# A change to a kernel

A Trainium2 kernel in raw Bass. Each change is traced through the code before it is run; then its result is given, and at the end why.

## The inputs

From the reference program:

~~~python
D_MODEL = 1024
BATCH = 1
SEQ = 256
DEPTH = 1
D_MIX = D_MODEL
C_CONV = D_MIX // 4
C_POOL = D_MIX // 4
C_ATTN = D_MIX - C_CONV - C_POOL
DIFF_HEADS = 4
DIFF_HEAD_DIM = C_ATTN // (2 * DIFF_HEADS)
CONV_WIDTH = 31
POOL_WINDOWS = (2, 4, 8, 16)
POOL_GROUP = C_POOL // len(POOL_WINDOWS)
N_IN = 2 * C_CONV + C_POOL + 3 * C_ATTN
N_EXPERT_GROUPS = 4
EXPERTS_PER_GROUP = 4
N_EXPERTS = N_EXPERT_GROUPS * EXPERTS_PER_GROUP
D_EXPERT = D_MODEL // 4
MOE_TOP_K = 2
ATTN_BLOCK = 128
NORM_EPS = 1e-6
DEPTH_2 = 2
HEAD_DIM = 64
A_Q_HEADS = 8
A_KV_HEADS = 2
WINDOW = 128
B_HEADS = 8
WIN_ROWS = 8
WIN_COLS = 16
QCOLS = 16
KCOLS = QCOLS + WIN_COLS
C_Q_HEADS = 8
C_KV_HEADS = 2
A_Q = A_Q_HEADS * HEAD_DIM
A_KV = A_KV_HEADS * HEAD_DIM
B_W = B_HEADS * HEAD_DIM
C_Q = C_Q_HEADS * HEAD_DIM
C_KV = C_KV_HEADS * HEAD_DIM
BRANCH_WIDTH = A_Q
N_BRANCH = 3
IN_SIZES = (A_Q, A_KV, A_KV, B_W, B_W, B_W, C_Q, C_KV, C_KV, N_BRANCH * D_MODEL)
D_FF = 2816
META = 16
BLOCK = 128
def setup_inputs(seed=0):
    out = dict(first_inputs(seed))
    for name, value in second_inputs(seed + 1).items():
        if name != "x":
            out[name + "_2"] = value
    return out
def setup_inputs(seed=0):
    import zlib
    import numpy as np
    out = dict(_drawn_inputs(seed))
    spreads = {}
    factors = {'conv_b': 3.695,
     'conv_ln_g': 4.726,
     'conv_ln_b': 7.047,
     'conv_pw_b': 3.74,
     'pool_scale': 3.844,
     'q_norm_g': 4.844,
     'k_norm_g': 4.341,
     'router_g_b': 8.0,
     'router_e_b': 8.0,
     'ffn1_norm_2': 6.122,
     'mix_norm_2': 8.0,
     'sink_a_2': 8.0,
     'rpb_b_2': 6.469,
     'qnorm_c_2': 8.0,
     'knorm_c_2': 8.0,
     'ffn2_norm_2': 6.295,
     'final_norm_2': 2.726}
    for name, (base, spread) in spreads.items():
        noise = np.random.default_rng([zlib.crc32(name.encode()), seed]).standard_normal(out[name].shape)
        drawn = base * np.exp(spread * noise) if base else spread * noise
        out[name] = __import__('jax').numpy.asarray(drawn.astype(out[name].dtype))
    for name, factor in factors.items():
        out[name] = (out[name] * factor).astype(out[name].dtype)
    return out
~~~

## The kernel

This version passes the check below. Parts that the changes do not touch are left out, as marked.

~~~python
from contextlib import ExitStack
import numpy as np
import concourse.bass as bass
from concourse import mybir
F32 = mybir.dt.float32
F32R = mybir.dt.float32r
I32 = mybir.dt.int32
ALU = mybir.AluOpType
ACT = mybir.ActivationFunctionType
AX = mybir.AxisListType
P = 128
D = 1024
KD = D // P
SEQ = 256
# ... lines 15 to 144 left out
def build(nc, stream, xT, cols, mats, b1mats, rpbz, u_rows, out):
    with ExitStack() as ctx:
# ... lines 147 to 154 left out
        x_hi = sb("x_hi", [P, KD, L], F32R)
        x_lo = sb("x_lo", [P, KD, L], F32R)
# ... lines 157 to 172 left out
        PS = ctx.enter_context(nc.psum_tensor("PS", [P, 8, 512], F32))
# ... lines 174 to 178 left out
        zero = small[:, 1:2]
# ... lines 180 to 221 left out
        def router_cols(at, n):
            return S_f[:, 1664 + at:1664 + at + n]
        o1_groups = router_cols(40, 40).rearrange("p (t r x) -> p t (r x)", t=2, r=5)[:, :, 0:4]
        root_t = router_cols(408, 2)
        def swap_tile(k):
            return G[:, 10 + k, :]
        a_hi_f, a_lo_f, x_hi_f, x_lo_f = (a[:, :, :].rearrange("p a b -> p (a b)") for a in (a_hi, a_lo, x_hi, x_lo))
# ... lines 229 to 239 left out
        before, iota = PT[:, 1024:1024 + P], PT[:, 1024 + P:1024 + 3 * P]
# ... lines 241 to 255 left out
        x_hi_done, x_lo_done = sem("x_hi_done"), sem("x_lo_done")
# ... lines 257 to 302 left out
        x_turned, x_tok_done = sem("x_turned"), sem("x_tok_done")
        group_ready, ranked, member_ready = sem("group_ready"), sem("ranked"), sem("member_ready")
# ... lines 305 to 342 left out
        def raw_wait(engine, n):
# ... lines 344 to 346 left out
            elif n >= B1_CHUNKS:
                engine.wait_ge(raw_landed[n % RING], 16 * (n // RING + 1) - RAW_LESS)
            elif q % (2 * RING) < RING:
# ... lines 350 to 387 left out
        def _(sp):
            def load_x(i):
                sp.dma_start(h[:, 2 * i:2 * i + 2, :], xT[:, 2 * i:2 * i + 2, :]).then_inc(h_landed[i], 16)
            def load_half(n, part):
                at = part * HALF
                sp.dma_start(raw[:, n, at:at + HALF], stream[n][:, at:at + HALF])\
                  .then_inc(raw_landed[n] if part else half_landed[n], 16)
# ... lines 395 to 471 left out
        def _(act):
# ... lines 473 to 482 left out
            def norm_hi(v, m, o, n_tok=L):
                act.wait_ge(out_free, o + 1)
                act.activation(x_hi[:, m, 0:n_tok], h[:, m, 0:n_tok], ACT.Copy,
                               scale=col[:, bass.ds(C_G + v * KD + m, 1)]).then_inc(x_hi_done, 1)
# ... lines 487 to 517 left out
            def half_split_hi(n, part):
                act.wait_ge(raw_landed[n] if part else half_landed[n], 16)
                act.activation(w_hi[:, n, part * HALF:(part + 1) * HALF], raw[:, n, part * HALF:(part + 1) * HALF], ACT.Copy)\
                   .then_inc(hi_done if part else half_hi, 1)
            def x_split_hi(i):
                act.wait_ge(h_landed[i], 16)
                for m in (2 * i, 2 * i + 1):
                    act.activation(x_hi[:, m, :], h[:, m, :], ACT.Copy,
                                   scale=col[:, C_G + m:C_G + m + 1]).then_inc(x_hi_done, 1)
# ... lines 527 to 552 left out
            def exp1(hd):
                for m in range(2):
                    for qt in range(2):
                        k, e = (qt + 1) * P, 2 * m + qt
                        act.wait_ge(logits1_ready, 4 * hd + e + 1)
                        act.activation(B1S(hd, m, qt, k), B1S(hd, m, qt, k), ACT.Exp, scale=-1.0, bias=b1c(hd, e),
# ... lines 559 to 600 left out
                                   bias=col[:, C_PWB + i:C_PWB + i + 1]).then_inc(conv_hi, 1)
            def pool_mix_hi():
                act.wait_ge(pool_out, 1)
                for i in range(2):
                    act.activation(a_hi[:, 2 + i, 0:SEQ], pool_acc(i), ACT.Copy,
                                   scale=col[:, C_PS + i:C_PS + i + 1]).then_inc(pool_hi, 1)
            def h_square(m):
                act.wait_ge(out_free, m + 1)
                act.activation(squares[:, m, :], h[:, m, 0:SEQ], ACT.Square).then_inc(h_squared, 1)
            for c in range(IN1 + OUT1):
                if 0 < c <= IN1 and IN1_ORDER[c - 1][0] in "qk":
                    head_tile(c - 1)
                if c == 1:
                    half_split_hi(2, 0)
                    half_split_hi(2, 1)
                    for m in range(KD // 2 + 1, KD):
                        square_in(m)
                    split_hi(AHEAD, AHEAD)
                if c == 6:
                    act.wait_ge(lam_exp, 1)
                    act.activation(lam_e, lam_sum, ACT.Exp).then_inc(lam_exp, 1)
                if c == 7:
                    values_out(0)
                    exp1(0)
                if c in (8, 18):
                    if c == 18:
                        conv_mix_hi()
                    split_hi(c + AHEAD, (c + AHEAD) % RING)
                    exp1(1 if c == 8 else 3)
                    continue
                if c == 9:
                    probs1_out(0)
                    conv_gates(0)
                if c == 10:
                    probs1_out(1)
                    o_square(0)
                    conv_gates(1)
                if c == 11:
                    o_square(1)
                if c == 13:
                    conv_out()
                if c == 14:
                    head_mix_hi(0)
                    head_mix_hi(1)
                    conv_square()
                if c == 16:
                    conv_silu()
                if c == 17:
                    values_out(1)
                    exp1(2)
                if c == 20:
                    act.activation(small[:, 112:113], zero, ACT.Sqrt)
                    probs1_out(2)
                if c == 21:
                    probs1_out(3)
                    o_square(2)
                    pool_mix_hi()
                    o_square(3)
                if c == 22:
                    head_mix_hi(2)
                    head_mix_hi(3)
                if c == 0:
                    continue
                if c < IN1 + OUT1 - 4:
                    split_hi(c + AHEAD, (c + AHEAD) % RING)
                    continue
                j = c - (IN1 + OUT1 - 4)
                if j == 0:
                    split_hi(c + AHEAD, (c + AHEAD) % RING)
                if j == 3:
                    h_square(2 * j)
                    norm_hi(1, 2 * j, 2 * j)
                    h_square(2 * j + 1)
                    norm_hi(1, 2 * j + 1, 2 * j + 1)
                    continue
                norm_hi(1, 2 * j, 2 * j)
                h_square(2 * j)
                if 0 < j < 3:
                    split_hi(c + AHEAD, (c + AHEAD) % RING)
                norm_hi(1, 2 * j + 1, 2 * j + 1)
# ... lines 681 to 691 stand in the diff
                act.activation(x_tok[1][t].rearrange("p (k c) -> p k c", k=2), PS[:, b:b + 2, :], ACT.Copy).then_inc(x_tok_done, 1)
            def gathered_out(m):
                act.wait_ge(gathered_hi, m + 1)
                act.activation(xg_all[0][:, :, m, :], PS[:, 2 * m % 4, :].rearrange("p (b s) -> p b s", b=GROUPS), ACT.Copy)\
                   .then_inc(xg_hi_done, 1)
            gathered_out(0)
            act.wait_ge(router_centred, 1)
            act.activation(router_cols(196, 8), router_cols(196, 8), ACT.Exp).then_inc(router_exp, 1)
            for m in range(1, 4):
                gathered_out(m)
            act.wait_ge(router_centred, 2)
            act.activation(router_cols(204, 10), router_cols(204, 10), ACT.Exp).then_inc(router_exp, 1)
            gathered_out(4)
            split_hi(MOE0 + 2, (MOE0 + 2) % RING)
            for m in range(5, KD):
                gathered_out(m)
            split_hi(MOE0 + 3, (MOE0 + 3) % RING)
            act.activation(router_cols(420, 1), zero, ACT.Silu)
            def gate_unit(u):
                act.wait_ge(chunk_used, up_at(u) + UP_C)
                if u in (0, 4 * GROUPS):
                    act.wait_ge(slot_gates_ready, 1 if u == 0 else 2)
                if u >= 2:
                    act.wait_ge(mixed_done, u - 1)
                b, j = u // 4, u % 4
                act.activation(gated[u % 2], PS[:, u % 2, 0:EXP_W], ACT.Silu, scale=slot_gates[:, b, 0:1])
                act.activation(upped[u % 2], PS[:, u % 2, EXP_W:2 * EXP_W], ACT.Copy, scale=slot_gates[:, b, 1 + j:2 + j])\
                   .then_inc(upped_done, 1)
            def act_T_out(u):
                act.wait_ge(act_turned, u + 1)
                if u >= 2:
                    act.wait_ge(act_T_lo, u - 1)
                if 0 < u < UNITS - 1:
                    act.activation(turned_act[u % 2], PS[:, 4 + u % 2, 0:EXP_W], ACT.Copy)
                act.activation(act_T[0][u % 2], PS[:, 4 + u % 2, 0:EXP_W], ACT.Copy).then_inc(act_T_hi, 1)
            def last_y_out():
                act.wait_ge(chunk_used, down_at(UNITS - 1) + DOWN_C)
                for x in range(2):
                    act.activation(y_slot[0][BLOCKS - 1][:, 512 * x:512 * (x + 1)], PS[:, 6 + x, :], ACT.Copy).then_inc(y_hi_done, 1)
            def y_out(b):
                act.wait_ge(chunk_used, down_at(4 * b + 3) + DOWN_C)
                act.activation(y_slot[0][b].rearrange("p (k c) -> p k c", k=2), PS[:, 6:8, :], ACT.Copy).then_inc(y_hi_done, 1)
            def slot_tok_out(j):
                act.wait_ge(member_turned, j + 1)
                n = 1 if j == 2 else 2
                act.activation(slot_tok[:, 2 * j:2 * j + n, :], PS[:, 2 + j % 2, 0:n * SEQ].rearrange("p (b t) -> p b t", b=n),
                               ACT.Copy).then_inc(slot_tok_done, 1)
            def surplus_out():
                act.wait_ge(gathered_hi, KD + 1)
                act.activation(y_slot[0][GROUPS].rearrange("p (k c) -> p k c", k=2), PS[:, 2:4, :], ACT.Copy).then_inc(xg_hi_done, 1)
            for n, u, q in MOE_ORDER:
                if q == UP_C and u < UNITS - 1:
                    gate_unit(u + 1)
                if n == up_at(1):
                    gate_unit(0)
                if n == up_at(1) + 2:
                    act_T_out(0)
                if n == down_at(UNITS - 1):
                    act_T_out(UNITS - 1)
                if n > MOE0:
                    split_hi(n + AHEAD, (n + AHEAD) % RING)
                if q == 0 and u >= 2:
                    act_T_out(u - 1)
                if q == 0 and u >= 5 and u % 4 == 1:
                    y_out((u - 5) // 4)
                if u == 7 and q in (1, 3):
                    slot_tok_out(q // 2)
                if u == 8 and q == 1:
                    slot_tok_out(2)
                if u == 4 and q == 1:
                    surplus_out()
            last_y_out()
            for m in range(KD):
                norm_hi(2, m, OUT1 + m)
                act.activation(in_squares[:, m, :], h[:, m, :], ACT.Square).then_inc(x_squared, 1)
            def final_gain(m):
                act.wait_ge(out_free, OUTS - KD + m + 1)
                if m == KD - 2:
                    act.activation(small[:, 112:113], zero, ACT.Sqrt)
                if m == KD - 1:
                    act.activation(S_sb[:, 0, 0, 0:SEQ], h[:, m, 0:SEQ], ACT.Square).then_inc(h_squared, 1)
                act.activation(qk[:, m, 0:SEQ], h[:, m, 0:SEQ], ACT.Copy,
                               scale=col[:, C_G + 8 * KD + m:C_G + 8 * KD + m + 1]).then_inc(final_gained, 1)
            for l in range(LAYERS):
# ... lines 776 to 805 left out
                def exp_tile(p, b, qt):
# ... lines 807 to 809 left out
                    act.activation(tile, tile, ACT.Exp, scale=-1.0, bias=minp[:, i:i + 1],
# ... lines 811 to 814 left out
                def m_exp(m):
                    act.wait_ge(m_logits_ready, l * 3 + m + 1)
                    if m == 1:
                        act.activation(Sm[0:48, 0:64], Sm[0:48, 0:64], ACT.Exp).then_inc(m_exp_done, 1)
                        return
                    act.activation(Sm[:, 0:L], Sm[:, 0:L], ACT.Exp, scale=-1.0, bias=minm[:, 0:1],
                                   accum_out=summ[:, 0:1]).then_inc(m_exp_done, 1)
                    if m == 0:
                        act.activation(summ[:, 1:2], minm[:, 0:1], ACT.Exp,
# ... lines 824 to 843 left out
                for s in range(PAIRS + 1):
# ... lines 845 to 859 left out
                    if s < 4:
                        for b in range(2):
                            i = 4 * (s % 2) + 2 * b
                            act.activation(snkp[:, i:i + 2], minp[:, i:i + 2], ACT.Exp,
# ... lines 864 to 900 left out
        def _(pe):
# ... lines 902 to 935 left out
            def ffn_up(cb, slot0, ob, bk0, tiles, n_tok, v):
                def turn(c, o, first):
                    for s in range(4):
                        chunk8(c + s, (slot0 + s) % RING, o + s, (bk0 + s) % 4, n_tok, x_hi, x_lo,
                               (x_lo_done, v * KD) if first and s == 0 else None)
# ... lines 941 to 965 left out
            def in_chunk(c):
# ... lines 967 to 972 left out
                for kt in range(KD):
                    if c < HALVES and kt == KD // 2:
                        pe.wait_ge(lo_done, c + 1)
                    if c == 0:
                        pe.wait_ge(x_lo_done, kt + 1)
                    mm = product(PS[:, c % 2, 0:SEQ], c % RING, kt, x_hi[:, kt, 0:SEQ], x_lo[:, kt, 0:SEQ], kt == 0, kt == KD - 1)
# ... lines 979 to 1151 left out
                    pv1(3)
            pe.wait_ge(warm_ready, 1)
            for _ in range(7):
                pe.matmul(PS[:, 7, 0:SEQ], S_f[:, 0:P], S_f[:, P:P + SEQ], start=True, stop=True)
            for c in range(IN1):
                in_chunk(c)
                beside_in(c)
            def mix_ready(kt):
                if kt < 2:
                    pe.wait_ge(conv_lo, kt + 1)
                elif kt < 4:
                    pe.wait_ge(pool_lo, kt - 1)
                else:
                    pe.wait_ge(head_lo, kt - 3)
            for i in range(2):
                pe.wait_ge(in_free[i], IN1 // 2)
            for x, kt in enumerate(KEYS_A):
                n = IN1 + x
                pe.wait_ge(lo_done, n + 1)
                mix_ready(kt)
                for m in (2, 3, 6, 7, 0, 4, 1, 5):
                    if x == 0 and m < 2:
                        pe.wait_ge(misc_free[m], len(MISC) // 2)
                    mm = pe_out1(n, m, m, kt, x == 0 and m < 4, False)
                mm.then_inc(chunk_used, 1)
                beside_in(n)
            def router(k):
                pe.wait_ge(out_free, k + 1)
                for u in range(2):
                    pe.matmul(PS[:, 4, 32 * u:32 * u + 20], h[:, k, u * P:(u + 1) * P], router_w[:, k, :],
                              start=(k == 0 and u == 0), stop=(k == KD - 1), skip_group_check=True)
            pe.wait_ge(router_w_ready, 1)
            ROUTER_AT = {(2, 0): (0, 1), (2, 1): (2,), (3, 0): (3, 4), (3, 1): (5, 6)}
            def out1_part(j, m, xs):
                n = IN1 + 4 + j
                for x in xs:
                    mm = pe_out1(n, 4 * m + x, 2 * j + m, KEYS_B[x], False, x == 3)
                if xs[-1] == 3:
                    if m == 0:
                        mm.then_inc(out1_even, 1)
                    else:
                        mm.then_inc(chunk_used, 1)
            for j in range(2):
                pe.wait_ge(lo_done, IN1 + 4 + j + 1)
                for x in (0, 1):
                    if j == 0:
                        mix_ready(KEYS_B[x])
                for m in range(2):
                    out1_part(j, m, (0, 1))
                if j == 0:
                    o_turn(2)
                    o_turn(3)
            for x in (2, 3):
                mix_ready(KEYS_B[x])
            for j in range(KD // 2):
                if j >= 2:
                    pe.wait_ge(lo_done, IN1 + 4 + j + 1)
                for m in range(2):
                    if j >= 2:
                        pe.wait_ge(out_free, 2 * j + m - KD // 2 + 1)
                    out1_part(j, m, (2, 3) if j < 2 else (0, 1, 2, 3))
                    for k in ROUTER_AT.get((j, m), ()):
                        router(k)
            def x_turn(of, done, t, bk, first, last):
                for k in range(first, last):
                    if t == 0:
                        pe.wait_ge(done, KD + k + 1)
                    mm = pe.transpose(PS[:, bk + k // 4, k % 4 * P:(k % 4 + 1) * P], of[:, k, t * P:(t + 1) * P].bitcast(F32), ident)
                if last == KD:
                    mm.then_inc(x_turned, 1)
            def square_sum(b, of, last):
                for u in range(2):
                    mm = pe.matmul(PS[:, b, 64 + 2 * u:66 + 2 * u], of[:, u * P:(u + 1) * P], ones[:, 0:2], start=False, stop=last,
                                   skip_group_check=True)
                return mm
            b = aux_begin()
            x_turn(x_hi, x_hi_done, 0, 6, 0, 4)
            pe.wait_ge(squares_summed, 2)
            square_sum(b, acc[:, 0:SEQ], False)
            router(KD - 1)
            pe.wait_ge(h_squared, KD)
            aux_end(square_sum(b, squares[:, KD - 1, :], True))
            x_turn(x_hi, x_hi_done, 0, 6, 4, KD)
            x_turn(x_hi, x_hi_done, 1, 2, 0, KD)
            x_turn(x_lo, x_lo_done, 0, 0, 0, KD)
            pe.wait_ge(x_tok_done, 1)
            x_turn(x_lo, x_lo_done, 1, 6, 0, KD)
            pe.wait_ge(order_landed, 16)
            pe.wait_ge(group_ready, 1)
            pe.matmul(PS[:, 4, 0:8], before, o1_groups, start=True, stop=False, skip_group_check=True)
            pe.matmul(PS[:, 4, 4:8], ones, o1_groups[:, 0, :], start=False, stop=True, skip_group_check=True).then_inc(ranked, 1)
            def keep_busy(n, to):
                for _ in range(n):
# ... lines 1245 to 1253 stand in the diff
                        pe.wait_ge(member_ready, t + 1)
                        mm = pe.matmul(PS[:, (2 * m + part) % 4, :], x_tok[part][t][:, m * P:(m + 1) * P],
                                       member[:, t, :, :].rearrange("p g s -> p (g s)"), start=(t == 0), stop=(t == 1))
                    mm.then_inc(out, 1)
            def gates_to_slots():
                pe.wait_ge(gates_ready, 1)
                pe.wait_ge(xg_hi_done, KD)
                for b in range(GROUPS):
                    for t in range(2):
                        mm = pe.matmul(PS[:, 2, 8 * b:8 * b + 5], member[:, t, b, :].bitcast(F32), tok_gates[:, t, 0:5],
                                       start=(t == 0), stop=(t == 1), skip_group_check=True)
                mm.then_inc(slot_gates_out, 1)
            def surplus_gates():
                pe.wait_ge(xg_lo_done, KD)
                pe.wait_ge(member_ready, 4)
                for t in range(2):
                    mm = pe.matmul(PS[:, 3, 0:5], surplus[:, t, :].bitcast(F32), tok_gates[:, t, 0:5], start=(t == 0), stop=(t == 1),
                                   skip_group_check=True)
                for t in range(2):
                    mm = pe.matmul(PS[:, 3, 8:12], ones, o1_groups[:, t, :], start=(t == 0), stop=(t == 1), skip_group_check=True)
                mm.then_inc(slot_gates_out, 1)
            def member_turn(j):
                if j == 0:
                    pe.wait_ge(xg_hi_done, KD + 1)
                    pe.wait_ge(xg_lo_done, KD + 1)
                if j == 2:
                    pe.wait_ge(slot_tok_done, 1)
                for b in (2 * j, 2 * j + 1):
                    for t in range(2):
                        if b > GROUPS:
                            continue
                        of = surplus[:, t, :] if b == GROUPS else member[:, t, b, :]
                        mm = pe.transpose(PS[:, 2 + j % 2, b % 2 * SEQ + t * P:b % 2 * SEQ + (t + 1) * P], of.bitcast(F32), ident)
                mm.then_inc(member_turned, 1)
            def gather_surplus(part, out):
                pe.wait_ge(slot_gates_ready, 2)
                if part == 1:
                    pe.wait_ge(xg_hi_done, KD + 1)
                for m in range(KD):
                    for t in range(2):
                        mm = pe.matmul(PS[:, 2 + m // 4, m % 4 * P:(m % 4 + 1) * P], x_tok[part][t][:, m * P:(m + 1) * P], surplus[:, t, :],
                                       start=(t == 0), stop=(t == 1), skip_group_check=True)
                mm.then_inc(out, 1)
            def expert_product(to, hi, lo, slot, at, first, last):
                wh, wl = w_hi[:, slot, at:at + 512], w_lo[:, slot, at:at + 512]
                pe.matmul(to, hi, wh, start=first, stop=False, skip_group_check=True)
                pe.matmul(to, lo, wh, start=False, stop=False, skip_group_check=True)
                return pe.matmul(to, hi, wl, start=False, stop=last, skip_group_check=True)
            def unit_up(n, u, q):
                pe.wait_ge(lo_done, n + 1)
                if q == 0 and u >= 2:
                    pe.wait_ge(upped_done, u - 1)
                if q == 0 and u == 4 * GROUPS:
                    pe.wait_ge(xg_hi_done, KD + 1)
                    pe.wait_ge(xg_lo_done, KD + 1)
                for k in (2 * q, 2 * q + 1):
                    if u == 0:
                        pe.wait_ge(xg_hi_done, max(k + 1, KD - 1))
                        pe.wait_ge(xg_lo_done, k + 1)
                    mm = expert_product(PS[:, u % 2, :], xg[0][u // 4][:, k, :], xg[1][u // 4][:, k, :], n % RING, k % 2 * 512,
                                        k == 0, k == KD - 1)
                mm.then_inc(chunk_used, 1)
            def unit_turn(u):
                pe.wait_ge(mixed_done, u + 1)
                if u >= 2:
                    pe.wait_ge(act_T_hi, u - 1)
                for k in range(2):
                    mm = pe.transpose(PS[:, 4 + u % 2, k * P:(k + 1) * P], mixed[u % 2][:, k * P:(k + 1) * P], ident)
                mm.then_inc(act_turned, 1)
            def unit_down(n, u, k):
                pe.wait_ge(lo_done, n + 1)
                if k == 0:
                    pe.wait_ge(act_T_lo, u + 1)
                    if u % 4 == 0 and u > 0:
                        pe.wait_ge(y_lo_done, u // 4)
                for x in range(2):
                    mm = expert_product(PS[:, 6 + x, :], act_T[0][u % 2][:, k * P:(k + 1) * P], act_T[1][u % 2][:, k * P:(k + 1) * P],
                                        n % RING, 512 * x, u % 4 == 0 and k == 0, u % 4 == 3 and k == 1)
                mm.then_inc(chunk_used, 1)
            def scatter(m, blocks):
# ... lines 1334 to 1375 left out
            for l in range(LAYERS):
# ... lines 1377 to 1385 left out
                for t, (kind, i) in enumerate(QKV_ORDER):
                    chunk8(cb + (c + t), (sl + c + t) % RING, ob + (o + t), (bk + o + t) % 4, nt if kind[0] == "q" else L, x_hi, x_lo,
                           (x_lo_done, (l * 3 + 3) * KD) if t == 0 else None)
                    for what, i in QKV_EVENTS.get(t, []):
# ... lines 1390 to 1399 left out
                        elif what == "sumC":
# ... lines 1401 to 1495 left out
                def gate(j):
                    chunk8(cb + (c + j), (sl + c + j) % RING, ob + (o + j), j % 2, nt, x_hi, x_lo, lag=2)
# ... lines 1498 to 1572 left out
            keep_busy(1, PS[:, bank(OUTS - 4), 0:SEQ])
# ... lines 1574 to 1578 left out
            keep_busy(3, PS[:, bank(OUTS - 4), 0:SEQ])
# ... lines 1580 to 1586 left out
        def _(dve):
# ... lines 1588 to 1596 left out
            def norm_lo(v, m, n_tok=L):
                dve.wait_ge(x_hi_done, v * KD + (m + 1))
                dve.scalar_tensor_tensor(x_lo[:, m, 0:n_tok], h[:, m, 0:n_tok], col[:, bass.ds(C_G + v * KD + m, 1)],
                                         x_hi[:, m, 0:n_tok].bitcast(F32), ALU.mult, ALU.subtract).then_inc(x_lo_done, 1)
# ... lines 1601 to 1675 left out
            dve.memset(zero, 0.0).then_inc(setup_done, 1)
            dve.wait_ge(cols_landed, 16)
            def half_split_lo(n, part):
                at = part * HALF
                dve.wait_ge(hi_done if part else half_hi, n + 1)
                dve.tensor_tensor(w_lo[:, n, at:at + HALF], raw[:, n, at:at + HALF], w_hi[:, n, at:at + HALF].bitcast(F32),
                                  ALU.subtract).then_inc(lo_done if part else half_lo, 1)
# ... lines 1683 to 1901 left out
            LG = router_cols(0, 40).rearrange("p (r x) -> p r x", r=10)
            LGt = router_cols(0, 40).rearrange("p (t r x) -> p t r x", t=2, r=5)
            o1, o2, rest = (router_cols(40 + 40 * i, 40).rearrange("p (r x) -> p r x", r=10) for i in range(3))
            m1, m2, first = router_cols(160, 10), router_cols(170, 10), router_cols(180, 10)
            g_exp = router_cols(196, 8).rearrange("p (t x) -> p t x", t=2)
            diff = router_cols(204, 10)
            gp, den, w2 = router_cols(214, 2), router_cols(216, 10), router_cols(226, 10)
            gates = router_cols(236, 32).rearrange("p (t r x) -> p t r x", t=2, r=4)
            ms_t, rs_t, t0_t, t1_t = (router_cols(400 + 2 * i, 2) for i in range(4))
# ... lines 1911 to 1920 left out
            dve.scalar_tensor_tensor(router_cols(0, 20), PS[:, b, 0:20], rs_t[:, 0:1], col[:, C_RB:C_RB + 20], ALU.mult, ALU.add)
            dve.scalar_tensor_tensor(router_cols(20, 20), PS[:, b, 32:52], rs_t[:, 1:2], col[:, C_RB:C_RB + 20], ALU.mult, ALU.add)\
# ... lines 1923 to 1983 left out
            step(dve.tensor_tensor(gates, router_cols(120, 40).rearrange("p (t r x) -> p t r x", t=2, r=5)[:, :, 1:5, :],
                                   o1_groups.unsqueeze(3).to_broadcast([P, 2, 4, 4]), ALU.mult))
            step(dve.tensor_reduce(tok_gates[:, :, 1:5], router_cols(236, 32).rearrange("p (t r x) -> p t x r", t=2, r=4), AX.X, ALU.add))
# ... lines 1987 to 2050 left out
            for l in range(LAYERS):
# ... lines 2052 to 2063 left out
                for t, (kind, i) in enumerate(QKV_ORDER):
# ... lines 2065 to 2074 left out
                    elif kind == "v":
# ... lines 2076 to 2092 left out
                    for what, i in QKV_EVENTS.get(t, []):
# ... lines 2094 to 2102 left out
                        elif what == "sumC":
# ... lines 2104 to 2115 left out
                def logits_tile(p, b, qt):
# ... lines 2117 to 2120 left out
                    elif p < 8:
                        bias = biasB[:, b, qt, :]
                        init = 3.0e38
                    else:
                        bias = zero.to_broadcast([P, L])
# ... lines 2126 to 2136 left out
                def m_logits(m):
                    dve.wait_ge(m_scores_out, l * 3 + m + 1)
                    dve.tensor_copy(small[0:1, 92:93], small[0:1, 93:94])
                    if m != 1:
                        dve.tensor_tensor_reduce(Sm[:, 0:L], PS[:, 6, 0:L],
                                                 zero.to_broadcast([P, L]) if m else mat[:, M_MA + 2 * L:M_MA + 3 * L],
# ... lines 2143 to 2462 left out
def kernel(**inputs):
# ... lines 2464 to 2486 left out
        both = np.concatenate([a["w_gate"][0, e], a["w_up"][0, e]], axis=1).reshape(UP_C, 2, P, 2 * EXP_W)
# ... lines 2488 to 2495 left out
    for l in range(LAYERS):
# ... lines 2497 to 2500 left out
        for part in (ka, kc, qc[:, pairs], qa[:, pairs], va, vc, vb, kb, qb, gates):
            put_w(part)
# ... lines 2503 to 2563 left out
~~~

## The check

Each version is built for the chip and then run in the instruction-level simulator with its race detector on. The run must end, and the outputs must be finite and agree with the reference within bounds. A version can fail by a data race, a semaphore race, a deadlock, NaN or inf, wrong values, a read of memory that it has not written, or a refusal by the build. The simulator fills memory that was never written with NaN and refuses most reads of bytes that still belong to an earlier tile.

## Change 1, to the kernel above

~~~diff
--- before.py
+++ after.py
@@ -681,11 +681,12 @@
                 h_square(2 * j + 1)
             act.wait_ge(ms_ready, 1)
             act.activation(root_t, router_cols(400, 2), ACT.Sqrt).then_inc(ms_rooted, 1)
-            act.activation(router_cols(420, 1), zero, ACT.Exp)
             for t in range(2):
                 act.wait_ge(x_turned, t + 1)
                 b = 2 if t else 6
                 act.activation(x_tok[0][t].rearrange("p (k c) -> p k c", k=2), PS[:, b:b + 2, :], ACT.Copy).then_inc(x_tok_done, 1)
+                if t == 0:
+                    act.activation(router_cols(420, 1), zero, ACT.Exp)
             for t in range(2):
                 act.wait_ge(x_turned, 3 + t)
                 b = 6 if t else 0
@@ -1245,9 +1246,10 @@
                     pe.matmul(to, ones, h[:, 0, 0:SEQ], start=True, stop=True, skip_group_check=True)
             pe.wait_ge(x_tok_done, 2)
             keep_busy(3, PS[:, 2, 0:SEQ])
-            pe.wait_ge(x_tok_done, 4)
             for m in range(KD):
                 for part, out in ((0, gathered_hi), (1, gathered_lo)):
+                    if m == 0:
+                        pe.wait_ge(x_tok_done, 2 * part + 2)
                     if m >= 2:
                         pe.wait_ge((xg_hi_done, xg_lo_done)[part], m - 1)
                     for t in range(2):
~~~

### Trace

1. The diff, in order.
 - ACT hunk: the dummy `act.activation(router_cols(420, 1), zero, ACT.Exp)` moves from before the first `x_tok` loop to after its t = 0 copy. It touches one column of S_f and increments nothing.
 - PE hunk: `pe.wait_ge(x_tok_done, 4)` before the gather loop is removed. At m = 0 each part now waits for `2 * part + 2`: 2 for part 0 and 4 for part 1. It concerns PSUM banks 0 to 3, `x_tok[part][t]` and `x_tok_done`.

2. The moved Exp. Does it clobber a live column? It writes column 420. The printed neighbours are `root_t` at 408 to 409 and the `ms_t` to `t1_t` group at 400 to 407. The only other printed write of 420 is the later `Silu` dummy on ACT, and no printed line reads the value. `zero` is memset under `setup_done` long before, and ACT reads it in an earlier dummy. The t = 0 copy's increment is attached to that copy, so the Exp does not alter the count. A Copy ahead of the Exp needs no special table, since the Trainium skill's ScalarE page says that cheap functions are in every set. This hunk closes.

3. The counts of `x_tok_done`. ACT's first loop gives 1 (t = 0, banks 6 and 7 to `x_tok[0][0]`) and 2 (t = 1, banks 2 and 3 to `x_tok[0][1]`). The second loop waits `x_turned` 3 + t and gives 3 (t = 0, `b = 6 if t else 0`, banks 0 and 1 to `x_tok[1][0]`) and 4 (t = 1, banks 6 and 7 to `x_tok[1][1]`).

4. Are the operands ready? Part 0 reads `x_tok[0][0]` and `x_tok[0][1]`, complete at 2. Part 1 reads `x_tok[1]`, complete at 4. `member` is guarded by `member_ready` t + 1. As read-after-write the new thresholds are exact; at m = 1 and later PE has already passed 4.

5. Are the output banks free? Outputs go to `(2 * m + part) % 4`. At m = 0 part 0 it is bank 0, m = 0 part 1 bank 1, m = 1 banks 2 and 3, m = 2 bank 0 again behind `xg_hi_done` 1, and m = 7 banks 2 and 3 behind count 6. For m = 1, banks 2 and 3 were drained at count 2, and `keep_busy` writes bank 2 on the same PE after count 2. The m = 1 writes close.

6. Bank 0 at m = 0 part 0. Its last writer was `x_turn(x_lo, x_lo_done, 0, 0, 0, KD)`: k = 0 to 3 fill bank 0, k = 4 to 7 fill bank 1. Its reader is ACT's third copy, `PS[:, 0:2, :]`, which raises `x_tok_done` to 3. The new code lets PE through at 2, and its matmul with `start=(t == 0)` writes all 512 columns of bank 0. Count 2 says only that the second copy ended; the third may not have started. The old wait for 4 was what covered this read.

7. Could another wait cover it? Between the wait and the matmul stands only `pe.wait_ge(member_ready, 1)`. The printed PE and ACT lines give it no link to the third copy: `before`/`o1_groups` feed `ranked`, and that chain needs `group_ready` and root values produced before the copies. ACT's `router_exp` increments come after `gathered_out(0)`, which needs `gathered_hi` 1 and so cannot precede the matmul. The vector-engine lines that set `member_ready` are left out and are not guessed at. `keep_busy` targets bank 2 and takes time without waiting for ACT's third copy. A late member build would make the overlap unlikely in time but would not order it.

8. Part 1 at m = 0 writes bank 1 after count 4, so that bank is free. ACT's fourth copy reads banks 6 and 7, which the gather never writes. Does the new wait loop hang? `x_turned` 3 and 4 come from transposes that PE issued before the gather, so ACT reaches 4 regardless. No deadlock follows.

9. The nature of the fault: PE writes and ACT reads bank 0 on all quadrants. The Trainium skill's PSUM page says that the hardware neither arbitrates nor stalls such a pair, raises a collision and gives the reader wrong data. Wrong `x_tok[1][0]` values could follow, but the unordered pair itself is met first.

10. Forecast: the Exp move is harmless, and the input side of the split wait is right. The output side loses the order between ACT's third copy and the first gather into bank 0. A data race on bank 0 is expected; the remaining doubt is an unseen order through `member_ready`.

Verdict before the run: it fails with a data race (chance of passing: 10 in 100).

### Result

The version failed with a data race.

~~~text
PsumBankConflict: PSUM bank conflict (core 0): PE WRITE(PS) and the earlier Activation READ(PS) both use PSUM bank 0, partitions 0-31, and nothing orders them: the earlier instruction is Activation instruction #129 and engine PE is only synchronized with Activation instructions through #128.
Prior Instruction I-850 : ACT Activation wait:S[x_turned]>=3 out=[dt.float32r@slot_tok_set:[[1280, 128], [1, 1024]]] in=[dt.float32@PS_set:[[4096, 128], [1, 1024]], 0, 1, 0] func=ActivationFunctionType.Copy  update:S[x_tok_done]++1
Current Instruction I-4272 :  PE Matmult wait:S[member_ready]>=1 out=[dt.float32@PS_set:[[4096, 128], [1, 512]]] in=[dt.float32r@x_hi_set:[[2176, 128], [1, 512]], dt.float32r@a_lo_set+4096:[[5984, 128], [1, 128]]] start_tensor_calc=True stop_tensor_calc=False tile_size=(128, 128) tile_position=(0, 0) 
~~~

## Trying a fix

Step 6 found this fault. Activation instruction #129 is its third copy, waiting on `x_turned` 3; PE, synchronized only through #128, writes bank 0. The `2 * part + 2` wait admits PE at 2. It must admit part 0 at 3 and part 1 at 4.

~~~diff
--- before.py
+++ after.py
@@ -1250,5 +1250,5 @@
                 for part, out in ((0, gathered_hi), (1, gathered_lo)):
                     if m == 0:
-                        pe.wait_ge(x_tok_done, 2 * part + 2)
+                        pe.wait_ge(x_tok_done, part + 3)
                     if m >= 2:
                         pe.wait_ge((xg_hi_done, xg_lo_done)[part], m - 1)
~~~

Count 3 orders the copy of banks 0 and 1 before the first gather; part 1 still waits for its last operand at 4. The fourth copy reads banks 6 and 7, which the gather never writes. Its increment follows the counted three on ACT, so the semaphore wait is safe. Both counts come from transposes issued earlier, so no deadlock arises. The remaining risk is a left-out reader that relied on 4 before `gathered_hi`. Chance of passing: 94 in 100.

The patched version passed the check.

The pass confirms that count 3 orders the copy before the first gather and that the build, the race detector and the values accept it; the patched version was not run on a chip. The patch cures the fault. Part 0 no longer overlaps the third copy, but its first product may still overlap the fourth, so part of the split survives. The moved Exp was not tested alone.

## Why change 1 failed

The waits before a PSUM write have to cover the other engines' earlier accesses to that bank and quadrant as well as the operands. For operands alone part 0 needs a lower count than for its output bank. Before the change one wait for all four copies met both needs. The PSUM page's rule is that a PE write and an ACT read in one bank and quadrant at once collide without a stall.

The trace in hindsight. The forecast was right, and step 6 decided it. The bank order in step 5 and the four `x_tok_done` counts in step 3 hold when recounted. Step 7 left open an order through `member_ready`, whose vector-engine lines are left out; the message settles that doubt, since the reported matmul carries `wait:S[member_ready]>=1` and is still unordered with the copy. Step 7's words on the root values feeding `group_ready` also rest partly on left-out lines.

To carry over. When a wait is split so that each consumer waits only for its inputs, check also that the lower count, or another wait, covers every earlier access by another engine to the PSUM bank and quadrant that the consumer writes.
